# Transformer block: windowed rotary attention, gated linear recurrence, adaptive and final normalisation

A Trainium2 kernel in Tile, and a series of changes to it. Each change is traced through the code, then its result is given.

The kernel normalises and modulates x, splits the projections' operands into high and low F32R parts (`hh` and `hl` for the modulated x), and forms each `project` result on the tensor engine as three products accumulated over eight `kc` steps in a [P, 1024] PSUM tile. Keys and queries are rotated and parked in DRAM tiles, and values stay in `vst`. Attention then runs per group `g` and block `n`, with a 128-key window, a sink column and a max-subtracted softmax, interleaved with gate projections. A recurrent branch uses a short convolution, two gates and `tensor_tensor_scan`, after which the branches are projected, mixed, multiplied by `w_out` and normalised. Pools give every tag a fixed number of slots, and the scheduler orders the engines and DMAs from the recorded tile accesses.

## The inputs

The reference program's inputs, by name, type and shape:

~~~text
x: float32 [1, 1024, 1024]
c: float32 [1, 1024]
positions: int32 [1, 1024]
w_ada: float32 [1, 1024, 3072]
b_ada: float32 [1, 3072]
norm_g: float32 [1, 1024]
w_in: float32 [1, 1024, 6656]
attn_sinks: float32 [1, 16]
conv_w: float32 [1, 4, 1024]
conv_b: float32 [1, 1024]
rg_wa: float32 [1, 4, 256, 256]
rg_ba: float32 [1, 1024]
rg_wx: float32 [1, 4, 256, 256]
rg_bx: float32 [1, 1024]
rg_lambda: float32 [1, 1024]
w_attn_proj: float32 [1, 1024, 1024]
w_rnn_proj: float32 [1, 1024, 1024]
w_out: float32 [1, 1024, 1024]
final_g: float32 [1024]
~~~

## The kernel

This version passes the check below.

~~~python
import math
from contextlib import ExitStack, nullcontext
import numpy as np
import concourse.bass as bass
import concourse.tile as tile
from concourse import mybir
from concourse.masks import make_identity
from concourse._compat import with_exitstack
F32 = mybir.dt.float32
F32R = mybir.dt.float32r
U32 = mybir.dt.uint32
I32 = mybir.dt.int32
BF16 = mybir.dt.bfloat16
AF = mybir.ActivationFunctionType
ALU = mybir.AluOpType
AX = mybir.AxisListType
PSUM = bass.MemoryType.PSUM
P = 128
S = 1024
D = 1024
KC = 8
HALF = 512
NH = 16
NG = 4
EPS = 1e-6
ROT = 16
THETA = 500000.0
PK_C, PK_BSH, PK_BSC, PK_NG, PK_CW, PK_CB, PK_BA, PK_BX, PK_LAM = (
    0, 8, 16, 24, 32, 64, 72, 80, 88)
PK_N = 96
def _split_const(u):
    t = u / (2.0 * math.pi)
    t -= round(t)
    a = round(t * 4096.0) / 4096.0
    b = round((t - a) * 2.0 ** 24) / 2.0 ** 24
    return a, b, t - a - b
@with_exitstack
def tile_hybrid_block(ctx, tc, x, pk, rows, posr, posi, invf, c_row, w_ss, w_gate, w_main, w_v,
                      w_g, w_ap, w_rp, w_out, out, dbg=None):
    nc = tc.nc
    V, A, G, T = nc.vector, nc.scalar, nc.gpsimd, nc.tensor
    def dma(dst, src, eng=nc.sync):
        dst, src = (a.bitcast(F32) if a.dtype == F32R else a for a in (dst, src))
        return eng.dma_start(dst, src)
    def f32(ap):
        return ap.bitcast(F32)
    const = ctx.enter_context(tc.tile_pool(name="const", bufs=1))
    wpool = ctx.enter_context(tc.tile_pool(name="wpool", bufs=2))
    hpool = ctx.enter_context(tc.tile_pool(name="hpool", bufs=16))
    psm = ctx.enter_context(tc.tile_pool(name="psm", bufs=2, space=PSUM))
    posr_t = const.tile([P, 64], I32, name="posr_t")
    dma(posr_t[:], posr)
    invf_t = const.tile([P, 1], F32, name="invf_t")
    dma(invf_t[:], invf)
    pk_t = const.tile([P, PK_N], F32, name="pk_t")
    dma(pk_t[:], pk)
    ident = const.tile([P, P], F32, name="ident")
    make_identity(nc, ident)
    def pcol(base, i):
        return pk_t[:, base + i:base + i + 1]
    def load_w(src, pool=wpool, lo=V, bufs=None):
        w32 = pool.tile([P, 1024], F32, tag="w32", name="w32", bufs=bufs)
        dma(w32[:], src)
        wh = pool.tile([P, 1024], F32R, tag="wh", name="wh", bufs=bufs)
        wl = pool.tile([P, 1024], F32R, tag="wl", name="wl", bufs=bufs)
        A.copy(wh[:], w32[:])
        lo.tensor_tensor(out=wl[:], in0=w32[:], in1=f32(wh[:]), op=ALU.subtract)
        return wh, wl
    def mm_k(ps, wh, wl, xh, xl, kc, nk=KC, col=None, terms="hl"):
        lo = kc * P if col is None else col
        w_h = wh[:, lo:lo + P]
        w_l = wl[:, lo:lo + P]
        prods = [(w_h, xh), (w_l, xh)] if "h" in terms else []
        if "l" in terms:
            prods.append((w_h, xl))
        for w, xx in prods:
            for hf in range(2):
                sl = slice(hf * HALF, (hf + 1) * HALF)
                mm = T.matmul(ps[:, sl], w, xx[kc][:, sl],
                              start=(kc == 0 and w is w_h and xx is xh),
                              stop=(kc == nk - 1 and xx is xl))
        return mm
    ps_pools = [psm]
    ps_turn = [0]
    def new_ps():
        pool = ps_pools[ps_turn[0] % len(ps_pools)]
        ps_turn[0] += 1
        return pool.tile([P, 1024], F32, tag="main", name="pmain")
    def project(src, xh, xl):
        wh, wl = load_w(src)
        ps = new_ps()
        for kc in range(KC):
            mm_k(ps, wh, wl, xh, xl, kc)
        return ps
    cs_d = tc.dram_tile([16, S], F32, name="cs_d")
    cs4_d = tc.dram_tile([16, 4, S], F32, name="cs4_d")
    k_d = tc.dram_tile([512, S], F32, name="k_d")
    q_d = [tc.dram_tile([512, S], F32, name=f"q_d{g}") for g in range(NG)]
    ya_d = [tc.dram_tile([2, P, S], F32, name=f"ya_d{g}") for g in range(NG)]
    sma_d = [tc.dram_tile([P, S], F32, name=f"sma_d{c}") for c in range(KC)]
    hh = [None] * KC
    hl = [None] * KC
    vs_ctx = ExitStack()
    vpool = vs_ctx.enter_context(tc.tile_pool(name="vpool", bufs=1))
    vst = vpool.tile([P, 8, NG, P], F32R, name="vst")
    ps3_ctx = ExitStack()
    ps3 = ps3_ctx.enter_context(tc.tile_pool(name="ps3", bufs=1, space=PSUM))
    sp8 = const.tile([P, 8], F32, name="sp8")
    rbig = const.tile([P, S], BF16, name="rbig")
    with ExitStack() as st:
        sp = st.enter_context(tc.tile_pool(name="start", bufs=1))
        pst = st.enter_context(tc.tile_pool(name="pst", bufs=2, space=PSUM))
        c_row_t = sp.tile([1, D], F32, tag="xt", name="c_row_t", bufs=10)
        dma(c_row_t[:], c_row)
        one_row = sp.tile([1, P], F32, name="one_row")
        V.memset(one_row[:], 1.0)
        c_bc = sp.tile([P, D], F32, name="c_bc")
        for hf in range(2):
            sl = slice(hf * HALF, (hf + 1) * HALF)
            pc = pst.tile([P, HALF], F32, tag="pt", name="pc")
            T.matmul(pc[:], one_row[:], c_row_t[:, sl], start=True, stop=True)
            A.copy(c_bc[:, sl], pc[:])
        xt = []
        starts = []
        wada = {}
        def load_ss(kc):
            for a in range(2):
                wa_t = sp.tile([P, D], F32, tag="xt", name="wada", bufs=10)
                dma(wa_t[:], w_ss[a * D + kc * P:a * D + (kc + 1) * P, :])
                wada[kc, a] = wa_t
        def load_xt(i):
            t = sp.tile([P, D], F32, tag="xt", name="xt", bufs=10)
            dma(t[:], x[i * P:(i + 1) * P, :])
            xt.append(t)
        mods = sp.tile([P, 16], F32, name="mods")
        gsc = sp.tile([P, 8], F32, name="gsc")
        def modulate(kc):
            for a in range(2):
                jk = sp.tile([P, D], BF16, tag="junk2", name="jk")
                V.scalar_tensor_tensor(out=jk[:], in0=wada[kc, a][:], scalar=1.0, in1=c_bc[:],
                                       op0=ALU.mult, op1=ALU.mult,
                                       accum_out=mods[:, a * 8 + kc:a * 8 + kc + 1])
            shf = mods[:, kc:kc + 1]
            sca = mods[:, 8 + kc:9 + kc]
            g1 = gsc[:, kc:kc + 1]
            V.tensor_tensor(out=shf, in0=shf, in1=pcol(PK_BSH, kc), op=ALU.add)
            V.tensor_tensor(out=sca, in0=sca, in1=pcol(PK_BSC, kc), op=ALU.add)
            V.scalar_tensor_tensor(out=g1, in0=sca, scalar=1.0, in1=pcol(PK_NG, kc),
                                   op0=ALU.add, op1=ALU.mult)
            return g1, shf
        def load_start(i):
            wsp = load_w(w_main[i], wpool if i < 2 else sp, G)
            starts.append((wsp, new_ps() if i < 2 else ps3.tile(
                [P, 1024], F32, name="ps_third")))
        def tiny(name, n=64):
            return sp.tile([P, n], F32, name=name)
        posf = tiny("posf")
        V.tensor_copy(posf[:], posr_t[:])
        ang = tiny("ang")
        V.tensor_scalar(out=ang[:], in0=posf[:], scalar1=invf_t[:, 0:1], scalar2=None,
                        op0=ALU.mult)
        def rnd(name, src, unit, n=64):
            m = 1.5 * 2.0 ** 23 * unit
            t = tiny(name, n)
            V.tensor_scalar(out=t[:], in0=src, scalar1=m, scalar2=m, op0=ALU.add,
                            op1=ALU.subtract)
            return t
        def sub(name, a, b, n=64):
            t = tiny(name, n)
            V.tensor_tensor(out=t[:], in0=a, in1=b, op=ALU.subtract)
            return t
        t2 = rnd("t2", ang[:], 2.0 ** 20)
        a1 = sub("a1", ang[:], t2[:])
        t1 = rnd("t1", a1[:], 2.0 ** 9)
        a0 = sub("a0", a1[:], t1[:])
        t0 = rnd("t0", a0[:], 2.0 ** -3)
        a00 = sub("a00", a0[:], t0[:])
        pieces = [(t2, 2.0 ** 20), (t1, 2.0 ** 9), (t0, 2.0 ** -3)]
        cons = [_split_const(u) for _, u in pieces]
        def weighted(name, which):
            t = tiny(name)
            for i, (piece, unit) in enumerate(pieces):
                k = float(cons[i][which] / unit)
                if i == 0:
                    V.tensor_scalar(out=t[:], in0=piece[:], scalar1=k, scalar2=None,
                                    op0=ALU.mult)
                else:
                    V.scalar_tensor_tensor(out=t[:], in0=piece[:], scalar=k, in1=t[:],
                                           op0=ALU.mult, op1=ALU.add)
            return t
        sa = weighted("sa", 0)
        ra = rnd("ra", sa[:], 1.0)
        fa = sub("fa", sa[:], ra[:])
        sb = weighted("sb", 1)
        tt = tiny("tt")
        V.tensor_tensor(out=tt[:], in0=fa[:], in1=sb[:], op=ALU.add)
        rt = rnd("rt", tt[:], 1.0)
        ft = sub("ft", tt[:], rt[:])
        sc_ = weighted("sc_", 2)
        V.scalar_tensor_tensor(out=sc_[:], in0=a00[:], scalar=1.0 / (2.0 * math.pi),
                               in1=sc_[:], op0=ALU.mult, op1=ALU.add)
        trn = sp.tile([P, 2, 64], F32, name="trn")
        V.tensor_tensor(out=trn[:, 1, :], in0=ft[:], in1=sc_[:], op=ALU.add)
        V.tensor_scalar(out=trn[:, 0, :], in0=trn[:, 1, :], scalar1=0.25, scalar2=None,
                        op0=ALU.add)
        trf = trn[:].rearrange("p a t -> p (a t)")
        r2 = rnd("r2", trf, 1.0, 128)
        V.tensor_tensor(out=trf, in0=trf, in1=r2[:], op=ALU.subtract)
        V.tensor_scalar(out=trf, in0=trf, scalar1=2.0 * math.pi, scalar2=3.1415925,
                        op0=ALU.mult, op1=ALU.min)
        V.tensor_scalar(out=trf, in0=trf, scalar1=-3.1415925, scalar2=None, op0=ALU.max)
        for i in range(8):
            load_xt(i)
        load_ss(0)
        load_start(0)
        ss = tiny("ss", 8)
        rr = tiny("rr", 8)
        xT = []
        for kc in range(KC):
            xT.append(sp.tile([P, S], F32, tag="xT", name="xT", bufs=8))
        late = {}
        for hf in range(2):
            for i in range(hf * 4, hf * 4 + 4):
                junk = sp.tile([P, D], BF16, tag="junk", name="junk")
                r1 = rr[:, i:i + 1]
                if i % 2 == 0:
                    A.activation(junk[:], xt[i][:], AF.Square, accum_out=ss[:, i:i + 1])
                else:
                    V.scalar_tensor_tensor(out=junk[:], in0=xt[i][:], scalar=1.0,
                                           in1=xt[i][:], op0=ALU.mult, op1=ALU.mult,
                                           accum_out=ss[:, i:i + 1])
                V.tensor_scalar(out=r1, in0=ss[:, i:i + 1], scalar1=1.0 / D, scalar2=EPS,
                                op0=ALU.mult, op1=ALU.add)
                A.activation(r1, r1, AF.Sqrt)
                V.reciprocal(r1, r1)
                xsc = V.tensor_scalar(out=xt[i][:], in0=xt[i][:], scalar1=r1, scalar2=None,
                                      op0=ALU.mult)
            for kc in range(KC):
                pt = pst.tile([P, HALF], F32, tag="pt", name="pt")
                for j in range(4):
                    T.transpose(pt[:, j * P:(j + 1) * P],
                                xt[hf * 4 + j][:, kc * P:(kc + 1) * P], ident[:])
                if hf == 1 and kc < 2:
                    late[kc] = pt
                else:
                    A.copy(xT[kc][:, hf * HALF:(hf + 1) * HALF], pt[:])
        for kc in range(KC):
            if kc == 0:
                load_start(1)
                load_start(2)
            else:
                load_ss(kc)
            with tc.issue_after(xsc.ins):
                g1, shf = modulate(kc)
            hh[kc] = hpool.tile([P, S], F32R, tag="H", name="hh")
            hl[kc] = hpool.tile([P, S], F32R, tag="H", name="hl")
            if kc in late:
                V.tensor_scalar(out=xT[kc][:, :HALF], in0=xT[kc][:, :HALF], scalar1=g1,
                                scalar2=shf, op0=ALU.mult, op1=ALU.add)
                V.tensor_scalar(out=xT[kc][:, HALF:], in0=late[kc][:], scalar1=g1,
                                scalar2=shf, op0=ALU.mult, op1=ALU.add)
            else:
                V.tensor_scalar(out=xT[kc][:], in0=xT[kc][:], scalar1=g1, scalar2=shf,
                                op0=ALU.mult, op1=ALU.add)
            last = A.copy(hh[kc][:], xT[kc][:])
            lo = G if kc < 6 else V
            lo.tensor_tensor(out=hl[kc][:], in0=xT[kc][:], in1=f32(hh[kc][:]),
                             op=ALU.subtract)
            if kc < 6:
                for (wh, wl), ps in starts:
                    mm_k(ps, wh, wl, hh, hl, kc, terms="h")
                for (wh, wl), ps in starts:
                    mm_k(ps, wh, wl, hh, hl, kc, terms="l")
        done = None
        for (wh, wl), ps in starts:
            with tc.issue_after(done.ins) if done else nullcontext():
                for kc in (6, 7):
                    done = mm_k(ps, wh, wl, hh, hl, kc)
        csn = sp.tile([P, 2, 64], F32, name="csn")
        with tc.issue_after(last.ins):
            A.activation(csn[:].rearrange("p a t -> p (a t)"), trf, AF.Sin)
        for a in range(2):
            dma(cs_d[a * 8:(a + 1) * 8, :].rearrange("f (b t) -> (f b) t", b=16),
                csn[:, a, :], G)
        dma(cs4_d, cs_d.unsqueeze(1).to_broadcast([16, 4, S]), G)
        lam_u = tiny("lam_u", 8)
        lam_w = tiny("lam_w", 8)
        lam_p = tiny("lam_p", 8)
        lam = pk_t[:, PK_LAM:PK_LAM + 8]
        with tc.issue_after(last.ins):
            A.activation(lam_u[:], lam, AF.Abs)
            A.activation(lam_u[:], lam_u[:], AF.Exp, scale=-1.0)
        V.tensor_scalar(out=lam_w[:], in0=lam_u[:], scalar1=2.0, scalar2=None, op0=ALU.add)
        V.reciprocal(lam_w[:], lam_w[:])
        V.tensor_tensor(out=lam_w[:], in0=lam_w[:], in1=lam_u[:], op=ALU.mult)
        lam_s = tiny("lam_s", 8)
        V.tensor_tensor(out=lam_s[:], in0=lam_w[:], in1=lam_w[:], op=ALU.mult)
        V.memset(lam_p[:], 1.0 / 19.0)
        for j in range(8, -1, -1):
            V.tensor_tensor(out=lam_p[:], in0=lam_p[:], in1=lam_s[:], op=ALU.mult)
            V.tensor_scalar(out=lam_p[:], in0=lam_p[:], scalar1=1.0 / (2 * j + 1),
                            scalar2=None, op0=ALU.add)
        V.tensor_tensor(out=lam_p[:], in0=lam_p[:], in1=lam_w[:], op=ALU.mult)
        V.tensor_scalar(out=lam_w[:], in0=lam, scalar1=-8.0, scalar2=0.0, op0=ALU.mult,
                        op1=ALU.max)
        V.scalar_tensor_tensor(out=sp8[:], in0=lam_p[:], scalar=16.0, in1=lam_w[:],
                               op0=ALU.mult, op1=ALU.add)
    with ExitStack() as st:
        rp = st.enter_context(tc.tile_pool(name="rope", bufs=1, reuse_waits="tile"))
        wv = [load_w(w_v[i]) for i in range(2)]
        cs_t = rp.tile([32, 2, S], F32, name="cs_t")
        for a in range(2):
            dma(cs_t[:, a, :], cs4_d[a * 8:(a + 1) * 8].rearrange("f j t -> (f j) t"), G)
        def rope_out(pa, pb, dst, scale=1.0):
            a32 = rp.tile([P, S], F32, tag="a32", name="a32")
            b32 = rp.tile([P, S], F32, tag="b32", name="b32")
            A.activation(a32[:], pa[:], AF.Copy, scale=scale)
            A.activation(b32[:], pb[:], AF.Copy, scale=scale)
            u = rp.tile([32, S], F32, tag="u", name="u")
            w = rp.tile([32, S], F32, tag="w", name="w")
            cs, sn = cs_t[:, 0, :], cs_t[:, 1, :]
            V.tensor_tensor(out=u[:], in0=a32[0:32, :], in1=sn, op=ALU.mult)
            V.tensor_tensor(out=a32[0:32, :], in0=a32[0:32, :], in1=cs, op=ALU.mult)
            V.tensor_tensor(out=w[:], in0=b32[0:32, :], in1=sn, op=ALU.mult)
            V.tensor_tensor(out=b32[0:32, :], in0=b32[0:32, :], in1=cs, op=ALU.mult)
            V.tensor_tensor(out=a32[0:32, :], in0=a32[0:32, :], in1=w[:], op=ALU.subtract)
            V.tensor_tensor(out=b32[0:32, :], in0=b32[0:32, :], in1=u[:], op=ALU.add)
            for i, src in ((0, a32), (1, b32)):
                hi = rp.tile([P, S], F32R, tag="rhi", name="rhi", bufs=2)
                lo = rp.tile([P, S], F32R, tag="rlo", name="rlo", bufs=2)
                A.copy(hi[:], src[:])
                V.tensor_tensor(out=lo[:], in0=src[:], in1=f32(hi[:]), op=ALU.subtract)
                dma(dst[i * P:(i + 1) * P, :], hi[:])
                dma(dst[(2 + i) * P:(3 + i) * P, :], lo[:])
        rope_out(starts[0][1], starts[1][1], k_d)
        pz = rp.tile([P, S], I32, name="pz")
        dma(pz[:], posi.to_broadcast([P, S]), G)
        V.tensor_scalar(out=rbig[:], in0=pz[:], scalar1=0.0, scalar2=200.0, op0=ALU.is_equal,
                        op1=ALU.mult)
        for th in range(2):
            ps = new_ps()
            for i in range(4):
                o = ps[:, i * 256:(i + 1) * 256]
                ts_ = slice((th * 4 + i) * P, (th * 4 + i + 1) * P)
                for kc in range(KC):
                    wh, wl = wv[kc // 4]
                    c0 = (kc % 4) * 256
                    T.matmul(o, hh[kc][:, ts_], wh[:, c0:c0 + 256], start=(kc == 0), stop=False)
                    T.matmul(o, hh[kc][:, ts_], wl[:, c0:c0 + 256], start=False, stop=False)
                    T.matmul(o, hl[kc][:, ts_], wh[:, c0:c0 + 256], start=False,
                             stop=(kc == KC - 1))
            pv = ps[:].rearrange("p (a c) -> p a c", c=64)
            vv = vst[:, th * 4:(th + 1) * 4, :, :].rearrange("p n g c -> p (n g) c")
            A.copy(vv[:, :, 0:64], pv)
            V.tensor_tensor(out=vv[:, :, 64:128], in0=pv, in1=f32(vv[:, :, 0:64]),
                            op=ALU.subtract)
        for g in range(NG):
            pa = project(w_main[2 + 2 * g], hh, hl) if g else starts[2][1]
            pb = project(w_main[3 + 2 * g], hh, hl)
            rope_out(pa, pb, q_d[g], 0.125)
    ps3_ctx.close()
    C_GA, C_XR, C_GR, C_MA, C_MR = 10, 18, 26, 34, 42
    psS = ctx.enter_context(tc.tile_pool(name="psS", bufs=1, space=PSUM))
    with ExitStack() as st:
        ap = st.enter_context(tc.tile_pool(name="attn", bufs=2, reuse_waits="tile"))
        a1p = st.enter_context(tc.tile_pool(name="attn1", bufs=1))
        ap2 = st.enter_context(tc.tile_pool(name="attn2", bufs=2, reuse_waits="tile"))
        psT = st.enter_context(tc.tile_pool(name="psT", bufs=1, space=PSUM))
        psV = st.enter_context(tc.tile_pool(name="psV", bufs=1, space=PSUM))
        mgt = a1p.tile([P, P], U32, name="mgt")
        mf = a1p.tile([P, P], F32, name="mf")
        G.memset(mf[:], 1.0)
        G.affine_select(out=mf[:], in_=mf[:], pattern=[[1, P]], compare_op=ALU.is_gt,
                        fill=0.0, base=0, channel_multiplier=-1)
        V.tensor_copy(mgt[:], mf[:])
        sink = a1p.tile([P, NH], F32, name="sink")
        dma(sink[:], rows[0:1, 2048:2048 + NH].to_broadcast([P, NH]))
        ga = {}
        fillers = []
        def do_ga(c):
            g, j = c // 2, c % 2
            if j == 0:
                ga[g] = ap.tile([P, 2, S], F32, tag="ga", name="ga")
            ps = project(w_main[C_GA + c], hh, hl)
            A.activation(ga[g][:, j, :], ps[:], AF.Sigmoid)
            V.tensor_tensor(out=ga[g][:, j, :], in0=ga[g][:, j, :], in1=ps[:], op=ALU.mult)
        def do_ma(c):
            ps = project(w_main[C_MA + c], hh, hl)
            sm = ap2.tile([P, S], F32, tag="sm", name="sm")
            A.activation(sm[:], ps[:], AF.Sigmoid)
            dma(sma_d[c], sm[:])
        def load_k(g):
            ks = ap2.tile([P, 2, S], F32R, tag="ks", name="ks")
            kv = k_d.rearrange("(b a r j) t -> b (a r) j t", b=2, a=2, r=32, j=4)
            for b in range(2):
                for rep in range(2):
                    dma(ks[rep * 64:(rep + 1) * 64, b, :], kv[b, :, g, :])
            return ks
        def load_q(g, tq):
            qs = ap2.tile([P, 4, 256], F32R, tag="qs", name="qs", bufs=4)
            dma(qs[:], q_d[g].rearrange("(a j) t -> a j t", j=4)[:, :, tq * 256:(tq + 1) * 256])
            return qs
        def unit(g, n, ks, qs, yq):
            qc = slice((n % 2) * P, (n % 2 + 1) * P)
            s_full = psS.tile([P, 1024], F32, tag="main", name="s_ps")
            s_ps = s_full[:].rearrange("p (j k) -> p j k", j=4)
            for j in range(4):
                k0 = (n - 1) * P if n else 0
                o = s_ps[:, j, :] if n else s_ps[:, j, P:]
                T.matmul(o, qs[:, j, qc], ks[:, 0, k0:(n + 1) * P], start=True, stop=False)
                T.matmul(o, qs[:, j, qc], ks[:, 1, k0:(n + 1) * P], start=False, stop=True)
            px = ap.tile([P, 4, P + 1], F32, tag="p", name="p", bufs=3)
            p = px[:, :, 0:P]
            gs = slice(g * 4, (g + 1) * 4)
            G.tensor_copy(px[:, :, P:P + 1], sink[:, gs].unsqueeze(2))
            A.copy(p, s_ps[:, :, P:])
            if n:
                V.copy_predicated(p, mgt[:].unsqueeze(1).to_broadcast([P, 4, P]),
                                  s_ps[:, :, 0:P])
            else:
                G.affine_select(out=p, in_=p, pattern=[[0, 4], [-1, P]],
                                compare_op=ALU.is_ge, fill=-1e30, base=0,
                                channel_multiplier=1)
            sm = ap.tile([P, 2, 4], F32, tag="small", name="small", bufs=4)
            nm, den = sm[:, 0, :], sm[:, 1, :]
            V.tensor_reduce(out=nm, in_=px[:], axis=AX.X, op=ALU.max, negate=True)
            for j in range(4):
                A.activation(px[:, j, :], px[:, j, :], AF.Exp, bias=nm[:, j:j + 1],
                             accum_out=den[:, j:j + 1])
            V.reciprocal(den, den)
            V.tensor_tensor(out=p, in0=p, in1=den.unsqueeze(2).to_broadcast([P, 4, P]),
                            op=ALU.mult)
            pt = psT.tile([P, 4, P], F32, tag="pt", name="pt")
            for j in range(4):
                T.transpose(pt[:, j, :], px[:, j, 0:P], ident[:])
            phc = ap.tile([P, 4, P], F32R, tag="phc", name="phc")
            plc = ap.tile([P, 4, P], F32R, tag="plc", name="plc")
            A.copy(phc[:], pt[:])
            V.tensor_tensor(out=plc[:], in0=pt[:], in1=f32(phc[:]), op=ALU.subtract)
            prods = []
            if n:
                php = ap.tile([P, 4, P], F32R, tag="php", name="php")
                plp = ap.tile([P, 4, P], F32R, tag="plp", name="plp")
                for d_, s_ in ((php, phc), (plp, plc)):
                    G.affine_select(out=d_[:], in_=f32(s_[:]), pattern=[[0, 4], [-1, P]],
                                    compare_op=ALU.is_gt, fill=0.0, base=0,
                                    channel_multiplier=1)
                    G.affine_select(out=s_[:], in_=f32(s_[:]), pattern=[[0, 4], [1, P]],
                                    compare_op=ALU.is_ge, fill=0.0, base=0,
                                    channel_multiplier=-1)
                    prods.append((n - 1, d_))
                    prods.append((n, s_))
            else:
                prods = [(n, phc), (n, plc)]
            pv = psV.tile([P, 4 * P], F32, tag="pv", name="pv")
            for i, (b, m) in enumerate(prods):
                T.matmul(pv[:], vst[:, b, g, :], m[:].rearrange("p j q -> p (j q)"),
                         start=(i == 0), stop=(i == len(prods) - 1))
            pvv = pv[:].rearrange("p (a e q) -> p a e q", a=2, e=2)
            ob = ap.tile([P, 2, P], F32, tag="ob", name="ob")
            A.copy(ob[0:64], pvv[64:128, :, 0, :])
            A.copy(ob[64:128], pvv[0:64, :, 1, :])
            yo = yq[:, :, (n % 4) * P:(n % 4 + 1) * P]
            V.tensor_tensor(out=yo[0:64], in0=pvv[0:64, :, 0, :], in1=ob[0:64], op=ALU.add)
            V.tensor_tensor(out=yo[64:128], in0=pvv[64:128, :, 1, :], in1=ob[64:128],
                            op=ALU.add)
            G.tensor_tensor(out=yo, in0=yo, in1=ga[g][:, :, n * P:(n + 1) * P], op=ALU.mult)
        ks = load_k(0)
        do_ga(0)
        do_ga(1)
        for g in range(NG):
            fill = []
            if g + 1 < NG:
                fill += [lambda c=2 * g + 2: do_ga(c), lambda c=2 * g + 3: do_ga(c)]
            fill += [lambda c=2 * g: do_ma(c), lambda c=2 * g + 1: do_ma(c)]
            ks_next = None
            yq = None
            for n in range(8):
                if n % 2 == 0:
                    qs = load_q(g, n // 2)
                if n % 4 == 0:
                    yq = ap.tile([P, 2, HALF], F32, tag="yq", name="yq")
                unit(g, n, ks, qs, yq)
                if n == 2 and g + 1 < NG:
                    ks_next = load_k(g + 1)
                if n % 4 == 3:
                    dma(ya_d[g].rearrange("a p t -> p a t")[:, :, (n - 3) * P:(n + 1) * P],
                        yq[:])
                if n % 2 == 1 and fill:
                    fill.pop(0)()
            for f in fill:
                f()
            ks = ks_next
    vs_ctx.close()
    ypool = ctx.enter_context(tc.tile_pool(name="ypool", bufs=16, reuse_waits="tile"))
    ps2 = ctx.enter_context(tc.tile_pool(name="ps2", bufs=1, space=PSUM, reuse_waits="tile"))
    ps_pools[:] = [psm, psm, psS, ps2]
    ps_turn[0] = 0
    yh = [None] * KC
    yl = [None] * KC
    with ExitStack() as st:
        rg = st.enter_context(tc.tile_pool(name="rnng", bufs=2, reuse_waits="tile"))
        rn = st.enter_context(tc.tile_pool(name="rnn", bufs=1, reuse_waits="tile"))
        for hb in range(4):
            xch, xcl = [], []
            for ic in range(2):
                c = 2 * hb + ic
                ps = project(w_main[C_XR + c], hh, hl)
                xc = rn.tile([P, S], F32, tag="xc", name="xc")
                V.tensor_scalar(out=xc[:], in0=ps[:], scalar1=pcol(PK_CW + 24, c),
                                scalar2=pcol(PK_CB, c), op0=ALU.mult, op1=ALU.add)
                for k in (2, 1, 0):
                    d = 3 - k
                    V.scalar_tensor_tensor(out=xc[:, d:], in0=ps[:, :S - d],
                                           scalar=pcol(PK_CW + 8 * k, c), in1=xc[:, d:],
                                           op0=ALU.mult, op1=ALU.add)
                h_ = rn.tile([P, S], F32R, tag="xch", name="xch", bufs=2)
                l_ = rn.tile([P, S], F32R, tag="xcl", name="xcl", bufs=2)
                A.copy(h_[:], xc[:])
                V.tensor_tensor(out=l_[:], in0=xc[:], in1=f32(h_[:]), op=ALU.subtract)
                xch.append(h_)
                xcl.append(l_)
            ggs = []
            for ic in range(2):
                c = 2 * hb + ic
                ps = project(w_main[C_GR + c], hh, hl)
                gg = rg.tile([P, S], F32, tag="gg", name="gg")
                A.activation(gg[:], ps[:], AF.Sigmoid)
                V.tensor_tensor(out=gg[:], in0=gg[:], in1=ps[:], op=ALU.mult)
                ggs.append(gg)
            wh, wl = load_w(w_g[hb])
            for oc in range(2):
                c = 2 * hb + oc
                gates = []
                for which in range(2):
                    ps = new_ps()
                    for ic in range(2):
                        mm_k(ps, wh, wl, xch, xcl, ic, nk=2,
                             col=which * 512 + ic * 256 + oc * P)
                    gates.append(ps)
                rz = rn.tile([P, S], F32, tag="rz", name="rz")
                it = rn.tile([P, S], F32, tag="it", name="it")
                av = rn.tile([P, S], F32, tag="av", name="av")
                th = rn.tile([P, S], F32, tag="th", name="th")
                A.activation(rz[:], gates[0][:], AF.Sigmoid, bias=pcol(PK_BA, c))
                A.activation(it[:], gates[1][:], AF.Sigmoid, bias=pcol(PK_BX, c))
                V.scalar_tensor_tensor(out=rz[:], in0=rz[:], scalar=sp8[:, c:c + 1],
                                       in1=rbig[:], op0=ALU.mult, op1=ALU.max)
                A.activation(th[:], rz[:], AF.Tanh)
                A.activation(av[:], rz[:], AF.Exp, scale=-1.0)
                xs = rn.tile([P, S], F32, tag="xc", name="xs")
                G.tensor_tensor(out=xs[:], in0=f32(xch[oc][:]), in1=f32(xcl[oc][:]), op=ALU.add)
                V.tensor_tensor(out=it[:], in0=it[:], in1=xs[:], op=ALU.mult)
                A.activation(rz[:], av[:], AF.Square)
                V.scalar_tensor_tensor(out=th[:], in0=rz[:], scalar=1.0, in1=th[:],
                                       op0=ALU.add, op1=ALU.mult)
                A.activation(th[:], th[:], AF.Sqrt, scale=2.0 ** 20)
                V.scalar_tensor_tensor(out=it[:], in0=th[:], scalar=2.0 ** -10, in1=it[:],
                                       op0=ALU.mult, op1=ALU.mult)
                V.tensor_tensor_scan(out=rz[:], data0=av[:], data1=it[:], initial=0.0,
                                     op0=ALU.mult, op1=ALU.add)
                V.tensor_tensor(out=rz[:], in0=rz[:], in1=ggs[oc][:], op=ALU.mult)
                yh[c] = ypool.tile([P, S], F32R, tag="Y", name="yh")
                yl[c] = ypool.tile([P, S], F32R, tag="Y", name="yl")
                A.copy(yh[c][:], rz[:])
                V.tensor_tensor(out=yl[c][:], in0=rz[:], in1=f32(yh[c][:]), op=ALU.subtract)
    tpool = ctx.enter_context(tc.tile_pool(name="tpool", bufs=8, reuse_waits="tile"))
    tail = ctx.enter_context(tc.tile_pool(name="tail", bufs=2))
    tail1 = ctx.enter_context(tc.tile_pool(name="tail1", bufs=1))
    tt = []
    for c in range(KC):
        ps = project(w_main[C_MR + c], hh, hl)
        t = tpool.tile([P, S], F32, tag="T", name="tt")
        A.activation(t[:], ps[:], AF.Sigmoid)
        tt.append(t)
    acc = tail1.tile([P, D], F32, name="acc")
    gate_bc = tail1.tile([P, D], F32, name="gate_bc")
    fg_bc = tail1.tile([P, D], F32, name="fg_bc")
    ones = tail1.tile([P, P], F32, name="ones")
    V.memset(ones[:], 1.0)
    dma(gate_bc[:], rows[0:1, 0:D].to_broadcast([P, D]))
    dma(fg_bc[:], rows[0:1, D:2 * D].to_broadcast([P, D]))
    for c in range(KC):
        wg = tail.tile([P, D], F32, tag="stage", name="wg")
        dma(wg[:], w_gate[c * P:(c + 1) * P, :])
        if c == 0:
            V.tensor_scalar(out=acc[:], in0=wg[:], scalar1=pcol(PK_C, c), scalar2=None,
                            op0=ALU.mult)
        else:
            V.scalar_tensor_tensor(out=acc[:], in0=wg[:], scalar=pcol(PK_C, c), in1=acc[:],
                                   op0=ALU.mult, op1=ALU.add)
    psg = new_ps()
    for hf in range(2):
        sl = slice(hf * HALF, (hf + 1) * HALF)
        T.matmul(psg[:, sl], ones[:], acc[:, sl], start=True, stop=True)
    V.tensor_tensor(out=gate_bc[:], in0=gate_bc[:], in1=psg[:], op=ALU.add)
    ah = [None] * KC
    al = [None] * KC
    for c in range(KC):
        ps = project(w_rp[c], yh, yl)
        V.tensor_tensor(out=tt[c][:], in0=tt[c][:], in1=ps[:], op=ALU.mult)
        y32 = tail.tile([P, S], F32, tag="stage", name="y32")
        dma(y32[:], ya_d[c // 2][c % 2])
        ah[c] = hpool.tile([P, S], F32R, tag="H", name="ah")
        al[c] = hpool.tile([P, S], F32R, tag="H", name="al")
        A.copy(ah[c][:], y32[:])
        V.tensor_tensor(out=al[c][:], in0=y32[:], in1=f32(ah[c][:]), op=ALU.subtract)
    mh = [None] * KC
    ml = [None] * KC
    wo = [None] * KC
    def load_wo(k, pool, tag):
        w32 = wpool.tile([P, 1024], F32, tag="w32", name="wo32")
        dma(w32[:], w_out[k * P:(k + 1) * P, :])
        V.tensor_tensor(out=w32[:], in0=w32[:], in1=gate_bc[:], op=ALU.mult)
        h_ = pool.tile([P, D], F32R, tag=tag, name="woh")
        l_ = pool.tile([P, D], F32R, tag=tag, name="wol")
        A.copy(h_[:], w32[:])
        V.tensor_tensor(out=l_[:], in0=w32[:], in1=f32(h_[:]), op=ALU.subtract)
        wo[k] = (h_, l_)
    for c in range(KC):
        ps = project(w_ap[c], ah, al)
        s_ = tail.tile([P, S], F32, tag="stage", name="sma")
        dma(s_[:], sma_d[c])
        V.tensor_tensor(out=s_[:], in0=s_[:], in1=ps[:], op=ALU.mult)
        V.tensor_tensor(out=tt[c][:], in0=tt[c][:], in1=s_[:], op=ALU.add)
        mh[c] = ypool.tile([P, S], F32R, tag="Y", name="mh")
        ml[c] = ypool.tile([P, S], F32R, tag="Y", name="ml")
        A.copy(mh[c][:], tt[c][:])
        V.tensor_tensor(out=ml[c][:], in0=tt[c][:], in1=f32(mh[c][:]), op=ALU.subtract)
        if c % 2:
            load_wo(c // 2, tpool, "T")
    for k in range(4, KC):
        load_wo(k, hpool, "H")
    def out_k(ps, t, k, halves=(0, 1)):
        ts_ = slice(t * P, (t + 1) * P)
        h_, l_ = wo[k]
        for lhs, w in ((mh, h_), (mh, l_), (ml, h_)):
            for hf in halves:
                sl = slice(hf * HALF, (hf + 1) * HALF)
                T.matmul(ps[:, sl], lhs[k][:, ts_], w[:, sl],
                         start=(k == 0 and w is h_ and lhs is mh),
                         stop=(k == KC - 1 and lhs is ml))
    xos = []
    def load_x(t):
        xo = hpool.tile([P, D], F32, tag="H", name="xo")
        dma(xo[:], x[t * P:(t + 1) * P, :])
        xos.append(xo)
    def finish(ps, t, parts):
        xo = xos[t]
        o = hpool.tile([P, D], F32, tag="H", name="o")
        fs = tail.tile([P, 4], F32, tag="fst", name="fst")
        n = D // parts
        sls = [slice(i * n, (i + 1) * n) for i in range(parts)]
        for i, sl in enumerate(sls):
            V.tensor_tensor(out=xo[:, sl], in0=xo[:, sl], in1=ps[:, sl], op=ALU.add)
            A.activation(o[:, sl], xo[:, sl], AF.Square, accum_out=fs[:, i:i + 1])
        if parts == 2:
            V.tensor_tensor(out=fs[:, 0:1], in0=fs[:, 0:1], in1=fs[:, 1:2], op=ALU.add)
        V.tensor_scalar(out=fs[:, 2:3], in0=fs[:, 0:1], scalar1=1.0 / D, scalar2=EPS,
                        op0=ALU.mult, op1=ALU.add)
        A.activation(fs[:, 2:3], fs[:, 2:3], AF.Sqrt)
        V.reciprocal(fs[:, 3:4], fs[:, 2:3])
        for sl in sls:
            V.scalar_tensor_tensor(out=o[:, sl], in0=xo[:, sl], scalar=fs[:, 3:4],
                                   in1=fg_bc[:, sl], op0=ALU.mult, op1=ALU.mult)
            dma(out[t * P:(t + 1) * P, sl], o[:, sl])
    for t in range(3):
        load_x(t)
    first = [new_ps() for _ in range(3)]
    for lo, hi in ((0, 4), (4, 8)):
        for t in range(3):
            for k in range(lo, hi):
                out_k(first[t], t, k)
    for t in range(3):
        finish(first[t], t, 1)
    for t in range(3, 8):
        load_x(t)
        ps = new_ps()
        if t < 7:
            for k in range(KC):
                out_k(ps, t, k)
        else:
            for hf in range(2):
                for k in range(KC):
                    out_k(ps, t, k, (hf,))
        finish(ps, t, 2 if t == 7 else 1)
def _main_cols():
    cols = []
    r1 = list(range(0, 8)) + list(range(16, 40))
    r2 = list(range(8, 16)) + list(range(40, 64))
    def quad(base):
        for rr in (r1, r2):
            cols.extend(base + 64 * j + d for d in rr for j in range(4))
    quad(1024)
    for g in range(4):
        quad(256 * g)
    cols.extend(range(1536, 1536 + 5 * 1024))
    return np.array(cols)
def _chunks(w):
    k, n = w.shape
    return np.ascontiguousarray(
        w.reshape(k // 128, 128, n // 128, 128).transpose(2, 1, 0, 3).reshape(n // 128, 128, k))
def _pc(v):
    return np.asarray(v).reshape(-1, 128).T
def arrange(inputs):
    i = {k: np.asarray(v) for k, v in inputs.items()}
    w_in = i["w_in"][0]
    w_ada = i["w_ada"][0]
    b_ada = i["b_ada"][0]
    cw = i["conv_w"][0]
    a = {}
    a["x"] = np.ascontiguousarray(i["x"][0])
    a["pk"] = np.ascontiguousarray(np.concatenate(
        [_pc(i["c"][0]), _pc(b_ada[:1024]), _pc(b_ada[1024:2048]), _pc(i["norm_g"][0])]
        + [_pc(cw[k]) for k in range(4)]
        + [_pc(i["conv_b"][0]), _pc(i["rg_ba"][0]), _pc(i["rg_bx"][0]), _pc(i["rg_lambda"][0])],
        axis=1))
    a["rows"] = np.concatenate([b_ada[2048:], i["final_g"], i["attn_sinks"][0]])[None, :]
    pos = i["positions"][0]
    a["posr"] = np.ascontiguousarray(
        np.broadcast_to(pos.reshape(1, 16, 64), (8, 16, 64)).reshape(128, 64))
    a["posi"] = np.ascontiguousarray(pos[None, :])
    f = (np.float32(THETA) ** (-np.arange(0, ROT, 2, dtype=np.float32) / np.float32(ROT)))
    a["invf"] = np.repeat(f.astype(np.float32), 16)[:, None].copy()
    a["c_row"] = np.ascontiguousarray(i["c"])
    a["w_ss"] = np.ascontiguousarray(w_ada[:, :2048].T)
    a["w_gate"] = np.ascontiguousarray(w_ada[:, 2048:])
    a["w_main"] = _chunks(w_in[:, _main_cols()])
    a["w_v"] = np.ascontiguousarray(
        w_in[:, 1280:1536].reshape(2, 4, 128, 256).transpose(0, 2, 1, 3).reshape(2, 128, 1024))
    wg = np.stack([i["rg_wa"][0], i["rg_wx"][0]], axis=1)
    a["w_g"] = np.ascontiguousarray(
        wg.reshape(4, 2, 2, 128, 256).transpose(0, 3, 1, 2, 4).reshape(4, 128, 1024))
    a["w_ap"] = _chunks(i["w_attn_proj"][0])
    a["w_rp"] = _chunks(i["w_rnn_proj"][0])
    a["w_out"] = np.ascontiguousarray(i["w_out"][0])
    return a
def kernel(**inputs):
    import concourse.bacc as bacc
    from concourse.bass_utils import run_bass_kernel_spmd
    arrays = arrange(inputs)
    nc = bacc.Bacc("TRN2", target_bir_lowering=False, num_devices=1)
    args = [nc.dram_tensor(n, a.shape, mybir.dt.from_np(a.dtype), kind="ExternalInput").ap()
            for n, a in arrays.items()]
    o = nc.dram_tensor("out", (S, D), F32, kind="ExternalOutput").ap()
    with tile.TileContext(nc, schedule_with_timeline_sim=True) as tc:
        tile_hybrid_block(tc, *args, o)
    r = run_bass_kernel_spmd(nc, [arrays], core_ids=[0])
    return np.asarray(r.results[0]["out"]).reshape(1, S, D)
~~~

## The check

Each version is built for the chip and then run in the instruction-level simulator with its race detector on. The run must end, and the outputs must be finite and agree with the reference within bounds. A version can fail by a data race (a PSUM bank conflict among them), a semaphore race, a deadlock, NaN or inf, wrong values, a read of memory that it has not written, or a refusal by the build. The simulator fills memory that was never written with NaN and refuses most reads of bytes that still belong to an earlier tile. Tile gives a tile its slot at its first write; tiles of one tag take their slots in the order in which the code first writes them, while other ready work may be reordered; a deadlock over slots is found when the kernel is built.

## Change 1, to the kernel above

This one passes the check and is taken as given; a later change starts from it.

~~~diff
--- before.py
+++ after.py
@@ -39,9 +39,9 @@
                       w_g, w_ap, w_rp, w_out, out, dbg=None):
     nc = tc.nc
     V, A, G, T = nc.vector, nc.scalar, nc.gpsimd, nc.tensor
-    def dma(dst, src, eng=nc.sync):
+    def dma(dst, src):
         dst, src = (a.bitcast(F32) if a.dtype == F32R else a for a in (dst, src))
-        return eng.dma_start(dst, src)
+        return nc.sync.dma_start(dst, src)
     def f32(ap):
         return ap.bitcast(F32)
     const = ctx.enter_context(tc.tile_pool(name="const", bufs=1))
@@ -66,6 +66,7 @@
         A.copy(wh[:], w32[:])
         lo.tensor_tensor(out=wl[:], in0=w32[:], in1=f32(wh[:]), op=ALU.subtract)
         return wh, wl
+    last_mm = [None]
     def mm_k(ps, wh, wl, xh, xl, kc, nk=KC, col=None, terms="hl"):
         lo = kc * P if col is None else col
         w_h = wh[:, lo:lo + P]
@@ -76,21 +77,21 @@
         for w, xx in prods:
             for hf in range(2):
                 sl = slice(hf * HALF, (hf + 1) * HALF)
-                mm = T.matmul(ps[:, sl], w, xx[kc][:, sl],
-                              start=(kc == 0 and w is w_h and xx is xh),
-                              stop=(kc == nk - 1 and xx is xl))
-        return mm
+                last_mm[0] = T.matmul(ps[:, sl], w, xx[kc][:, sl],
+                                      start=(kc == 0 and w is w_h and xx is xh),
+                                      stop=(kc == nk - 1 and xx is xl))
     ps_pools = [psm]
     ps_turn = [0]
     def new_ps():
         pool = ps_pools[ps_turn[0] % len(ps_pools)]
         ps_turn[0] += 1
         return pool.tile([P, 1024], F32, tag="main", name="pmain")
-    def project(src, xh, xl):
+    def project(src, xh, xl, after=None):
         wh, wl = load_w(src)
         ps = new_ps()
-        for kc in range(KC):
-            mm_k(ps, wh, wl, xh, xl, kc)
+        with tc.issue_after(after.ins) if after else nullcontext():
+            for kc in range(KC):
+                mm_k(ps, wh, wl, xh, xl, kc)
         return ps
     cs_d = tc.dram_tile([16, S], F32, name="cs_d")
     cs4_d = tc.dram_tile([16, 4, S], F32, name="cs4_d")
@@ -281,8 +282,8 @@
             A.activation(csn[:].rearrange("p a t -> p (a t)"), trf, AF.Sin)
         for a in range(2):
             dma(cs_d[a * 8:(a + 1) * 8, :].rearrange("f (b t) -> (f b) t", b=16),
-                csn[:, a, :], G)
-        dma(cs4_d, cs_d.unsqueeze(1).to_broadcast([16, 4, S]), G)
+                csn[:, a, :])
+        dma(cs4_d, cs_d.unsqueeze(1).to_broadcast([16, 4, S]))
         lam_u = tiny("lam_u", 8)
         lam_w = tiny("lam_w", 8)
         lam_p = tiny("lam_p", 8)
@@ -307,10 +308,9 @@
                                op0=ALU.mult, op1=ALU.add)
     with ExitStack() as st:
         rp = st.enter_context(tc.tile_pool(name="rope", bufs=1, reuse_waits="tile"))
-        wv = [load_w(w_v[i]) for i in range(2)]
         cs_t = rp.tile([32, 2, S], F32, name="cs_t")
         for a in range(2):
-            dma(cs_t[:, a, :], cs4_d[a * 8:(a + 1) * 8].rearrange("f j t -> (f j) t"), G)
+            dma(cs_t[:, a, :], cs4_d[a * 8:(a + 1) * 8].rearrange("f j t -> (f j) t"))
         def rope_out(pa, pb, dst, scale=1.0):
             a32 = rp.tile([P, S], F32, tag="a32", name="a32")
             b32 = rp.tile([P, S], F32, tag="b32", name="b32")
@@ -334,9 +334,10 @@
                 dma(dst[(2 + i) * P:(3 + i) * P, :], lo[:])
         rope_out(starts[0][1], starts[1][1], k_d)
         pz = rp.tile([P, S], I32, name="pz")
-        dma(pz[:], posi.to_broadcast([P, S]), G)
+        dma(pz[:], posi.to_broadcast([P, S]))
         V.tensor_scalar(out=rbig[:], in0=pz[:], scalar1=0.0, scalar2=200.0, op0=ALU.is_equal,
                         op1=ALU.mult)
+        wv = [load_w(w_v[i], rp, V, 2) for i in range(2)]
         for th in range(2):
             ps = new_ps()
             for i in range(4):
@@ -384,8 +385,8 @@
             ps = project(w_main[C_GA + c], hh, hl)
             A.activation(ga[g][:, j, :], ps[:], AF.Sigmoid)
             V.tensor_tensor(out=ga[g][:, j, :], in0=ga[g][:, j, :], in1=ps[:], op=ALU.mult)
-        def do_ma(c):
-            ps = project(w_main[C_MA + c], hh, hl)
+        def do_ma(c, after=None):
+            ps = project(w_main[C_MA + c], hh, hl, after)
             sm = ap2.tile([P, S], F32, tag="sm", name="sm")
             A.activation(sm[:], ps[:], AF.Sigmoid)
             dma(sma_d[c], sm[:])
~~~

## Change 2, on top of change 1

This one passes the check and is taken as given; some later changes start from it.

~~~diff
--- before.py
+++ after.py
@@ -67,6 +67,7 @@
         lo.tensor_tensor(out=wl[:], in0=w32[:], in1=f32(wh[:]), op=ALU.subtract)
         return wh, wl
     last_mm = [None]
+    marks = [None] * KC
     def mm_k(ps, wh, wl, xh, xl, kc, nk=KC, col=None, terms="hl"):
         lo = kc * P if col is None else col
         w_h = wh[:, lo:lo + P]
@@ -92,6 +93,7 @@
         with tc.issue_after(after.ins) if after else nullcontext():
             for kc in range(KC):
                 mm_k(ps, wh, wl, xh, xl, kc)
+                marks[kc] = last_mm[0]
         return ps
     cs_d = tc.dram_tile([16, S], F32, name="cs_d")
     cs4_d = tc.dram_tile([16, 4, S], F32, name="cs4_d")
@@ -264,19 +266,12 @@
                 V.tensor_scalar(out=xT[kc][:], in0=xT[kc][:], scalar1=g1, scalar2=shf,
                                 op0=ALU.mult, op1=ALU.add)
             last = A.copy(hh[kc][:], xT[kc][:])
-            lo = G if kc < 6 else V
-            lo.tensor_tensor(out=hl[kc][:], in0=xT[kc][:], in1=f32(hh[kc][:]),
-                             op=ALU.subtract)
-            if kc < 6:
-                for (wh, wl), ps in starts:
-                    mm_k(ps, wh, wl, hh, hl, kc, terms="h")
-                for (wh, wl), ps in starts:
-                    mm_k(ps, wh, wl, hh, hl, kc, terms="l")
-        done = None
-        for (wh, wl), ps in starts:
-            with tc.issue_after(done.ins) if done else nullcontext():
-                for kc in (6, 7):
-                    done = mm_k(ps, wh, wl, hh, hl, kc)
+            G.tensor_tensor(out=hl[kc][:], in0=xT[kc][:], in1=f32(hh[kc][:]),
+                            op=ALU.subtract)
+            for (wh, wl), ps in starts:
+                mm_k(ps, wh, wl, hh, hl, kc, terms="h")
+            for (wh, wl), ps in starts:
+                mm_k(ps, wh, wl, hh, hl, kc, terms="l")
         csn = sp.tile([P, 2, 64], F32, name="csn")
         with tc.issue_after(last.ins):
             A.activation(csn[:].rearrange("p a t -> p (a t)"), trf, AF.Sin)
~~~

## Change 3, to the kernel above

~~~diff
--- before.py
+++ after.py
@@ -480,7 +480,7 @@
                     qs = load_q(g, n // 2)
                 if n % 4 == 0:
                     yq = ap.tile([P, 2, HALF], F32, tag="yq", name="yq")
-                unit(g, n, ks, qs, yq)
+                qk = unit(g, n, ks, qs, yq)
                 if n == 2 and g + 1 < NG:
                     ks_next = load_k(g + 1)
                 if n % 4 == 3:
@@ -493,8 +493,8 @@
             ks = ks_next
     vs_ctx.close()
     ypool = ctx.enter_context(tc.tile_pool(name="ypool", bufs=16, reuse_waits="tile"))
-    ps2 = ctx.enter_context(tc.tile_pool(name="ps2", bufs=1, space=PSUM, reuse_waits="tile"))
-    ps_pools[:] = [psm, psm, psS, ps2]
+    ps2 = ctx.enter_context(tc.tile_pool(name="ps2", bufs=2, space=PSUM, reuse_waits="tile"))
+    ps_pools[:] = [psm, psm, ps2, ps2]
     ps_turn[0] = 0
     yh = [None] * KC
     yl = [None] * KC
~~~

The change binds the result of `unit` to `qk`, gives `ps2` two buffers, and makes `new_ps` rotate over `psm` and `ps2` without `psS`. Two things are to be checked: whether every PSUM pool open once `ps2` is entered fits together in the eight banks, and whether the new rotation gives each accumulator, including the `gates` pair and `first`, a slot whose earlier tile has been read.

PSUM has eight 2 KiB banks per partition. `psm` is entered on `ctx` with two slots of [P, 1024] F32, 4 KiB each, and so holds four banks to the end of the function. `psS` is also entered on `ctx`, before the attention stack, and its `s_full` tile is 4 KiB, two more banks. `psT` and `psV` close with the attention stack, `ps3` with `ps3_ctx.close()`, and `pst` with the start stack.

When `ps2` is entered, six banks are therefore taken and two remain. Its tiles come from `new_ps`, 4 KiB each, and `bufs=2` asks for four banks: 4 + 2 + 4 is ten. Leaving `psS` out of `ps_pools` stops new tiles from going there but does not close the pool.

The rotation `[psm, psm, ps2, ps2]` names four distinct slots per four calls, enough for the two `gates` and the three `first` tiles, and `qk` receives None and is never read. Neither matters, because the pool `ps2` cannot be laid out and the build stops there.

Verdict: the build refuses it.

Result: the version was refused by the build.

~~~text
ValueError: Not enough space for pool "ps2" with 8 kb per partition, max_allocated=0 in MemoryType.PSUM. There was 2 banks left
  Pool allocated at kernel.py:496
  line 747, in kernel: tile_hybrid_block(tc, *args, o)
~~~

## Change 4, on top of change 2

~~~diff
--- before.py
+++ after.py
@@ -58,16 +58,15 @@
     make_identity(nc, ident)
     def pcol(base, i):
         return pk_t[:, base + i:base + i + 1]
-    def load_w(src, pool=wpool, lo=V, bufs=None):
-        w32 = pool.tile([P, 1024], F32, tag="w32", name="w32", bufs=bufs)
+    def load_w(src, pool=wpool, lo=V):
+        w32 = pool.tile([P, 1024], F32, tag="w32", name="w32")
         dma(w32[:], src)
-        wh = pool.tile([P, 1024], F32R, tag="wh", name="wh", bufs=bufs)
-        wl = pool.tile([P, 1024], F32R, tag="wl", name="wl", bufs=bufs)
+        wh = pool.tile([P, 1024], F32R, tag="wh", name="wh")
+        wl = pool.tile([P, 1024], F32R, tag="wl", name="wl")
         A.copy(wh[:], w32[:])
         lo.tensor_tensor(out=wl[:], in0=w32[:], in1=f32(wh[:]), op=ALU.subtract)
         return wh, wl
     last_mm = [None]
-    marks = [None] * KC
     def mm_k(ps, wh, wl, xh, xl, kc, nk=KC, col=None, terms="hl"):
         lo = kc * P if col is None else col
         w_h = wh[:, lo:lo + P]
@@ -93,7 +92,6 @@
         with tc.issue_after(after.ins) if after else nullcontext():
             for kc in range(KC):
                 mm_k(ps, wh, wl, xh, xl, kc)
-                marks[kc] = last_mm[0]
         return ps
     cs_d = tc.dram_tile([16, S], F32, name="cs_d")
     cs4_d = tc.dram_tile([16, 4, S], F32, name="cs4_d")
@@ -332,7 +330,7 @@
         dma(pz[:], posi.to_broadcast([P, S]))
         V.tensor_scalar(out=rbig[:], in0=pz[:], scalar1=0.0, scalar2=200.0, op0=ALU.is_equal,
                         op1=ALU.mult)
-        wv = [load_w(w_v[i], rp, V, 2) for i in range(2)]
+        wv = [load_w(w_v[0]), load_w(w_v[1])]
         for th in range(2):
             ps = new_ps()
             for i in range(4):
@@ -398,13 +396,13 @@
             return qs
         def unit(g, n, ks, qs, yq):
             qc = slice((n % 2) * P, (n % 2 + 1) * P)
-            s_full = psS.tile([P, 1024], F32, tag="main", name="s_ps")
-            s_ps = s_full[:].rearrange("p (j k) -> p j k", j=4)
+            s_ps = psS.tile([P, 4, 256], F32, tag="S", name="s_ps")
             for j in range(4):
                 k0 = (n - 1) * P if n else 0
                 o = s_ps[:, j, :] if n else s_ps[:, j, P:]
                 T.matmul(o, qs[:, j, qc], ks[:, 0, k0:(n + 1) * P], start=True, stop=False)
-                T.matmul(o, qs[:, j, qc], ks[:, 1, k0:(n + 1) * P], start=False, stop=True)
+                qk = T.matmul(o, qs[:, j, qc], ks[:, 1, k0:(n + 1) * P], start=False,
+                              stop=True)
             px = ap.tile([P, 4, P + 1], F32, tag="p", name="p", bufs=3)
             p = px[:, :, 0:P]
             gs = slice(g * 4, (g + 1) * 4)
@@ -461,6 +459,7 @@
             V.tensor_tensor(out=yo[64:128], in0=pvv[64:128, :, 1, :], in1=ob[64:128],
                             op=ALU.add)
             G.tensor_tensor(out=yo, in0=yo, in1=ga[g][:, :, n * P:(n + 1) * P], op=ALU.mult)
+            return qk
         ks = load_k(0)
         do_ga(0)
         do_ga(1)
@@ -476,7 +475,7 @@
                     qs = load_q(g, n // 2)
                 if n % 4 == 0:
                     yq = ap.tile([P, 2, HALF], F32, tag="yq", name="yq")
-                unit(g, n, ks, qs, yq)
+                qk = unit(g, n, ks, qs, yq)
                 if n == 2 and g + 1 < NG:
                     ks_next = load_k(g + 1)
                 if n % 4 == 3:
@@ -489,8 +488,8 @@
             ks = ks_next
     vs_ctx.close()
     ypool = ctx.enter_context(tc.tile_pool(name="ypool", bufs=16, reuse_waits="tile"))
-    ps2 = ctx.enter_context(tc.tile_pool(name="ps2", bufs=1, space=PSUM, reuse_waits="tile"))
-    ps_pools[:] = [psm, psm, psS, ps2]
+    ps2 = ctx.enter_context(tc.tile_pool(name="ps2", bufs=2, space=PSUM, reuse_waits="tile"))
+    ps_pools[:] = [psm, psm, ps2, ps2]
     ps_turn[0] = 0
     yh = [None] * KC
     yl = [None] * KC
~~~

The change loads `wv` through `wpool`, removes `marks` and the `bufs` argument, shapes the score tile under tag "S", returns `qk` from `unit`, and rotates `new_ps` over `psm` and a two-buffer `ps2`. Two things are to be checked: whether both `wv` pairs keep their `wpool` slots until the V matmuls have read them, and whether all PSUM pools open alongside `ps2` fit in eight banks.

`wpool` gives `w32`, `wh` and `wl` two slots each. Entries 0 and 1 of `starts` have released theirs once the `kc` 7 matmuls are done, and the two `load_w(w_v[...])` calls take one slot each. The V matmuls read `wv[0]` at `kc` 0 to 3 and `wv[1]` at `kc` 4 to 7. The following load, in `project(w_main[3 + 2 * g], hh, hl)` for `g` 0, is traced after them and waits for their release, while they wait for nothing of it. This place holds.

`psS = ctx.enter_context(...)` still stands before the attention stack, so the pool lives to the end of the function. Its "S" tile is 4 × 256 F32, 4 KiB per partition, the same two banks as the [P, 1024] tile it replaces. `psm` holds two such slots, four banks. After the attention stack has closed `psT` and `psV`, six of the eight banks are still owned.

`ps2` with `bufs=2` and [P, 1024] F32 tiles needs four banks where two are free. Dropping `psS` from `ps_pools` returns none of its banks, so the build cannot place `ps2`.

Verdict: the build refuses it.

Result: the version was refused by the build.

~~~text
ValueError: Not enough space for pool "ps2" with 8 kb per partition, max_allocated=0 in MemoryType.PSUM. There was 2 banks left
  Pool allocated at kernel.py:491
  line 742, in kernel: tile_hybrid_block(tc, *args, o)
~~~

## Change 5, on top of change 2

~~~diff
--- before.py
+++ after.py
@@ -39,9 +39,9 @@
                       w_g, w_ap, w_rp, w_out, out, dbg=None):
     nc = tc.nc
     V, A, G, T = nc.vector, nc.scalar, nc.gpsimd, nc.tensor
-    def dma(dst, src):
+    def dma(dst, src, eng=nc.sync):
         dst, src = (a.bitcast(F32) if a.dtype == F32R else a for a in (dst, src))
-        return nc.sync.dma_start(dst, src)
+        return eng.dma_start(dst, src)
     def f32(ap):
         return ap.bitcast(F32)
     const = ctx.enter_context(tc.tile_pool(name="const", bufs=1))
@@ -58,16 +58,15 @@
     make_identity(nc, ident)
     def pcol(base, i):
         return pk_t[:, base + i:base + i + 1]
-    def load_w(src, pool=wpool, lo=V, bufs=None):
-        w32 = pool.tile([P, 1024], F32, tag="w32", name="w32", bufs=bufs)
+    def load_w(src, pool=wpool, lo=V):
+        w32 = pool.tile([P, 1024], F32, tag="w32", name="w32")
         dma(w32[:], src)
-        wh = pool.tile([P, 1024], F32R, tag="wh", name="wh", bufs=bufs)
-        wl = pool.tile([P, 1024], F32R, tag="wl", name="wl", bufs=bufs)
+        wh = pool.tile([P, 1024], F32R, tag="wh", name="wh")
+        wl = pool.tile([P, 1024], F32R, tag="wl", name="wl")
         A.copy(wh[:], w32[:])
         lo.tensor_tensor(out=wl[:], in0=w32[:], in1=f32(wh[:]), op=ALU.subtract)
         return wh, wl
     last_mm = [None]
-    marks = [None] * KC
     def mm_k(ps, wh, wl, xh, xl, kc, nk=KC, col=None, terms="hl"):
         lo = kc * P if col is None else col
         w_h = wh[:, lo:lo + P]
@@ -93,7 +92,6 @@
         with tc.issue_after(after.ins) if after else nullcontext():
             for kc in range(KC):
                 mm_k(ps, wh, wl, xh, xl, kc)
-                marks[kc] = last_mm[0]
         return ps
     cs_d = tc.dram_tile([16, S], F32, name="cs_d")
     cs4_d = tc.dram_tile([16, 4, S], F32, name="cs4_d")
@@ -303,9 +301,10 @@
                                op0=ALU.mult, op1=ALU.add)
     with ExitStack() as st:
         rp = st.enter_context(tc.tile_pool(name="rope", bufs=1, reuse_waits="tile"))
+        wv = [load_w(w_v[i]) for i in range(2)]
         cs_t = rp.tile([32, 2, S], F32, name="cs_t")
         for a in range(2):
-            dma(cs_t[:, a, :], cs4_d[a * 8:(a + 1) * 8].rearrange("f j t -> (f j) t"))
+            dma(cs_t[:, a, :], cs4_d[a * 8:(a + 1) * 8].rearrange("f j t -> (f j) t"), G)
         def rope_out(pa, pb, dst, scale=1.0):
             a32 = rp.tile([P, S], F32, tag="a32", name="a32")
             b32 = rp.tile([P, S], F32, tag="b32", name="b32")
@@ -329,10 +328,9 @@
                 dma(dst[(2 + i) * P:(3 + i) * P, :], lo[:])
         rope_out(starts[0][1], starts[1][1], k_d)
         pz = rp.tile([P, S], I32, name="pz")
-        dma(pz[:], posi.to_broadcast([P, S]))
+        dma(pz[:], posi.to_broadcast([P, S]), G)
         V.tensor_scalar(out=rbig[:], in0=pz[:], scalar1=0.0, scalar2=200.0, op0=ALU.is_equal,
                         op1=ALU.mult)
-        wv = [load_w(w_v[i], rp, V, 2) for i in range(2)]
         for th in range(2):
             ps = new_ps()
             for i in range(4):
@@ -356,11 +354,11 @@
             rope_out(pa, pb, q_d[g], 0.125)
     ps3_ctx.close()
     C_GA, C_XR, C_GR, C_MA, C_MR = 10, 18, 26, 34, 42
-    psS = ctx.enter_context(tc.tile_pool(name="psS", bufs=1, space=PSUM))
     with ExitStack() as st:
         ap = st.enter_context(tc.tile_pool(name="attn", bufs=2, reuse_waits="tile"))
         a1p = st.enter_context(tc.tile_pool(name="attn1", bufs=1))
         ap2 = st.enter_context(tc.tile_pool(name="attn2", bufs=2, reuse_waits="tile"))
+        psS = st.enter_context(tc.tile_pool(name="psS", bufs=1, space=PSUM))
         psT = st.enter_context(tc.tile_pool(name="psT", bufs=1, space=PSUM))
         psV = st.enter_context(tc.tile_pool(name="psV", bufs=1, space=PSUM))
         mgt = a1p.tile([P, P], U32, name="mgt")
@@ -380,8 +378,8 @@
             ps = project(w_main[C_GA + c], hh, hl)
             A.activation(ga[g][:, j, :], ps[:], AF.Sigmoid)
             V.tensor_tensor(out=ga[g][:, j, :], in0=ga[g][:, j, :], in1=ps[:], op=ALU.mult)
-        def do_ma(c, after=None):
-            ps = project(w_main[C_MA + c], hh, hl, after)
+        def do_ma(c):
+            ps = project(w_main[C_MA + c], hh, hl)
             sm = ap2.tile([P, S], F32, tag="sm", name="sm")
             A.activation(sm[:], ps[:], AF.Sigmoid)
             dma(sma_d[c], sm[:])
@@ -404,7 +402,8 @@
                 k0 = (n - 1) * P if n else 0
                 o = s_ps[:, j, :] if n else s_ps[:, j, P:]
                 T.matmul(o, qs[:, j, qc], ks[:, 0, k0:(n + 1) * P], start=True, stop=False)
-                T.matmul(o, qs[:, j, qc], ks[:, 1, k0:(n + 1) * P], start=False, stop=True)
+                qk = T.matmul(o, qs[:, j, qc], ks[:, 1, k0:(n + 1) * P], start=False,
+                              stop=True)
             px = ap.tile([P, 4, P + 1], F32, tag="p", name="p", bufs=3)
             p = px[:, :, 0:P]
             gs = slice(g * 4, (g + 1) * 4)
@@ -461,6 +460,7 @@
             V.tensor_tensor(out=yo[64:128], in0=pvv[64:128, :, 1, :], in1=ob[64:128],
                             op=ALU.add)
             G.tensor_tensor(out=yo, in0=yo, in1=ga[g][:, :, n * P:(n + 1) * P], op=ALU.mult)
+            return qk
         ks = load_k(0)
         do_ga(0)
         do_ga(1)
@@ -476,7 +476,7 @@
                     qs = load_q(g, n // 2)
                 if n % 4 == 0:
                     yq = ap.tile([P, 2, HALF], F32, tag="yq", name="yq")
-                unit(g, n, ks, qs, yq)
+                qk = unit(g, n, ks, qs, yq)
                 if n == 2 and g + 1 < NG:
                     ks_next = load_k(g + 1)
                 if n % 4 == 3:
@@ -489,8 +489,8 @@
             ks = ks_next
     vs_ctx.close()
     ypool = ctx.enter_context(tc.tile_pool(name="ypool", bufs=16, reuse_waits="tile"))
-    ps2 = ctx.enter_context(tc.tile_pool(name="ps2", bufs=1, space=PSUM, reuse_waits="tile"))
-    ps_pools[:] = [psm, psm, psS, ps2]
+    ps2 = ctx.enter_context(tc.tile_pool(name="ps2", bufs=2, space=PSUM, reuse_waits="tile"))
+    ps_pools[:] = [psm, psm, ps2, ps2]
     ps_turn[0] = 0
     yh = [None] * KC
     yl = [None] * KC
~~~

The change loads `wv` into `wpool` before `rope_out`, issues the `cs_t` and `pz` loads from GpSimd, scopes `psS` to attention, gives `ps2` two buffers, and returns `qk` from `unit`. Two things are to be checked: whether the GpSimd-issued reads of `cs4_d` wait for its `nc.sync` write to land, and whether `ps2` fits in the PSUM banks beside the pools still open.

`dma(cs4_d, ...)` passes no engine and is issued by `nc.sync`; both `cs_t` loads now pass `G`. Two queues give no order by themselves, and the DMA page of the Trainium skill says that a copy reading what an earlier one wrote needs a wait on the earlier one's semaphore. `cs4_d` is a `dram_tile`, so its accesses are recorded: both reads, rows 0 to 7 and 8 to 15, follow the single write that covers all 16, and GpSimd waits for that write's full completion count. `pz` reads only the input `posi`. `wv` fills the two `wpool` slots per tag that `starts` 0 and 1 leave, and the next load there, the `g` 0 `pb` projection, is traced after the V matmuls.

In attention `psm` has four banks, `psS` two, `psT` and `psV` one each: eight. All but `psm` are on `st`, which closes before `ps2` is entered, and `ps3` and `pst` closed earlier. `ps2` takes two slots of two banks, so four plus four fill the eight. `qk` is returned and never used.

Verdict: it passes the check.

Result: the version passed the check.
